# A change to a kernel

A Trainium2 kernel in raw Bass. Each change is traced through the code before it is run; then its result is given, and at the end why.

## The inputs

From the reference program:

~~~python
D_MODEL = 2048
BATCH = 1
SEQ = 512
DEPTH = 1
CTX_LEN = 256
GRID_W = 64
W_CONV = 1024
CONV_K = 3
SSM_H = 16
SSM_P = 64
W_SSM = 1024
SSM_G = W_SSM // SSM_H
W_FFT = 1024
FFT_GROUPS = 4
FFT_GW = W_FFT // FFT_GROUPS
N_BRANCH = 3
RMS_EPS = 1e-6
U_OFF = 4 * W_CONV
IN_WIDTH = 4 * W_CONV + 2 * W_SSM + 2 * W_FFT + N_BRANCH * D_MODEL
kernel_name = "hybrid_conv_s5_fnet_parallel_dit_block"
_drawn_inputs = setup_inputs
def setup_inputs(seed: int = 0) -> dict:
    key = jax.random.key(seed)
    ks = jax.random.split(key, 26)
    f32 = jnp.float32
    nrm = lambda k, shape, std: jax.random.normal(k, shape, f32) * std
    inp = {}
    inp['x'] = nrm(ks[0], (BATCH, SEQ, D_MODEL), 1.0)
    inp['c'] = nrm(ks[1], (BATCH, D_MODEL), 1.0)
    inp['ctx'] = nrm(ks[2], (BATCH, CTX_LEN, D_MODEL), 1.0)
    inp['c_ctx'] = nrm(ks[3], (D_MODEL,), 1.0)
    inp['w_ada'] = nrm(ks[4], (DEPTH, D_MODEL, 3 * D_MODEL), 0.5 * D_MODEL ** -0.5)
    inp['b_ada'] = nrm(ks[5], (DEPTH, 3 * D_MODEL), 0.01)
    inp['g_pre'] = 1.0 + nrm(ks[6], (DEPTH, D_MODEL), 0.02)
    inp['g_post'] = 1.0 + nrm(ks[7], (DEPTH, D_MODEL), 0.02)
    inp['w_in'] = nrm(ks[8], (DEPTH, D_MODEL, IN_WIDTH), D_MODEL ** -0.5)
    inp['conv_w'] = nrm(ks[9], (DEPTH, CONV_K, W_CONV), CONV_K ** -0.5)
    inp['ssm_lam_re'] = -0.5 + nrm(ks[10], (DEPTH, 2, SSM_G, SSM_P), 0.01)
    inp['ssm_lam_im'] = (math.pi * jnp.arange(SSM_P, dtype=f32)
                         + nrm(ks[11], (DEPTH, 2, SSM_G, SSM_P), 0.01))
    inp['ssm_log_dt'] = jax.random.uniform(ks[12], (DEPTH, 2, SSM_G), f32,
                                           minval=math.log(1e-3), maxval=math.log(1e-1))
    inp['ssm_b_re'] = nrm(ks[13], (DEPTH, 2, SSM_G, SSM_P, SSM_H), (2 * SSM_H) ** -0.5)
    inp['ssm_b_im'] = nrm(ks[14], (DEPTH, 2, SSM_G, SSM_P, SSM_H), (2 * SSM_H) ** -0.5)
    inp['ssm_c_re'] = nrm(ks[15], (DEPTH, 2, SSM_G, SSM_H, SSM_P), SSM_P ** -0.5)
    inp['ssm_c_im'] = nrm(ks[16], (DEPTH, 2, SSM_G, SSM_H, SSM_P), SSM_P ** -0.5)
    inp['ssm_d'] = nrm(ks[17], (DEPTH, W_SSM), 1.0)
    inp['glu_wa'] = nrm(ks[18], (DEPTH, W_SSM, W_SSM), W_SSM ** -0.5)
    inp['glu_wb'] = nrm(ks[19], (DEPTH, W_SSM, W_SSM), W_SSM ** -0.5)
    inp['fourier_w'] = nrm(ks[20], (DEPTH, W_FFT, W_FFT), W_FFT ** -0.5)
    inp['proj_a'] = nrm(ks[21], (DEPTH, W_CONV, D_MODEL), W_CONV ** -0.5)
    inp['proj_b'] = nrm(ks[22], (DEPTH, W_SSM, D_MODEL), W_SSM ** -0.5)
    inp['proj_c'] = nrm(ks[23], (DEPTH, W_FFT, D_MODEL), W_FFT ** -0.5)
    inp['w_out'] = nrm(ks[24], (DEPTH, D_MODEL, D_MODEL), D_MODEL ** -0.5)
    return inp
def setup_inputs(seed=0):
    import zlib
    import numpy as np
    out = dict(_drawn_inputs(seed))
    spreads = {}
    factors = {'ctx': 64.0,
     'c_ctx': 64.0,
     'b_ada': 4.727,
     'g_pre': 5.057,
     'g_post': 67.201,
     'ssm_lam_re': 64.0,
     'ssm_lam_im': 37.824,
     'ssm_log_dt': 44.936,
     'ssm_b_re': 55.168,
     'ssm_b_im': 54.864,
     'ssm_c_re': 54.632,
     'ssm_c_im': 52.896,
     'ssm_d': 4.103,
     'glu_wa': 3.598,
     'glu_wb': 5.848,
     'proj_b': 3.57,
     'fourier_w': 2.997,
     'proj_c': 2.998}
    for name, (base, spread) in spreads.items():
        noise = np.random.default_rng([zlib.crc32(name.encode()), seed]).standard_normal(out[name].shape)
        drawn = base * np.exp(spread * noise) if base else spread * noise
        out[name] = __import__('jax').numpy.asarray(drawn.astype(out[name].dtype))
    for name, factor in factors.items():
        out[name] = (out[name] * factor).astype(out[name].dtype)
    return out
~~~

## The kernel

This version passes the check below. Parts that the changes do not touch are left out, as marked.

~~~python
import math
import numpy as np
import concourse.bass as bass
from concourse import mybir
F32 = mybir.dt.float32
F32R = mybir.dt.float32r
I32 = mybir.dt.int32
ALU = mybir.AluOpType
ACT = mybir.ActivationFunctionType
D = 2048
T = 512
TC = 256
GRID = 64
W = 1024
H, P, G = 16, 64, 64
FG, FGW = 4, 256
EPS = 1e-6
KD, KW = D // 128, W // 128
TT, CT = T // 128, TC // 128
L = 8
NC, NX = TC // L, T // L
NQ = NC + NX
TU = TC + T
GB = 128 // H
NB = G // GB
PB = GB // 2
COL = dict(xa=0, ba=W, ca=2 * W, za=3 * W, u=4 * W, zb=5 * W, f=6 * W, zc=7 * W, gl=8 * W)
NSLOT = 4
TAB = 2 * (L + 1) * 2 * GB + 2 * 2 * GB * H
GC = 256
UNIT = 8
V_BADA, V_GPRE, V_CONV, V_C, V_CC, V_END = 0, 32, 48, 72, 88, 104
class Count:
    def __init__(self, eng, sem):
        self.eng, self.sem, self.n, self.added = eng, sem, 0, 0
    def add(self, ins):
        ins.then_inc(self.sem, 1)
        self.n = self.n + 1
        self.added += 1
        return self.n
    def wait(self, n=None):
        self.eng.wait_ge(self.sem, self.n if n is None else n)
    def link(self, ins):
        self.add(ins)
        self.wait()
def repeat(eng, n, body, counts=(), peel=0):
    starts = [c.n for c, _ in counts]
    if ROLLED:
        for i in range(peel):
            body(i)
        with eng.Fori(peel, n) as i:
            for (c, per), s in zip(counts, starts):
                c.n = i * per + s
                before = c.added
            body(i)
            assert all(c.added - before == per for c, per in counts)
        for (c, per), s in zip(counts, starts):
            c.n = s + n * per
    else:
        for i in range(n):
            body(i)
            for (c, per), s in zip(counts, starts):
                assert c.n == s + (i + 1) * per, (c.n, s, i, per)
ROLLED = True
def sl(i, size):
    return bass.ds(i * size, size)
def program(nc, x, c, ctx, c_ctx, w_ada, b_ada, g_pre, g_post, w_in, conv_w, lam_re, lam_im, log_dt,
# ... lines 68 to 70 left out
    glu_wa, glu_wb, fourier_w = glu_wa[0], glu_wb[0], fourier_w[0]
    proj_a, proj_b, proj_c, w_out = proj_a[0], proj_b[0], proj_c[0], w_out[0]
    base = [(nc.sbuf_base + 31) // 32 * 32]
    top = nc.sbuf_usable_end
    def at(name, shape, off, dt=F32):
        n = int(np.prod(shape[1:])) * 4
        assert off + n <= top, (name, off, n, top)
        return nc.alloc_sbuf_tensor_at(name, shape, dt, offset=off)
    class Region:
        def __init__(self, start):
            self.p = start
        def __call__(self, name, shape, dt=F32):
            t = at(name, shape, self.p, dt)
            self.p += int(np.prod(shape[1:])) * 4
            self.p = (self.p + 31) // 32 * 32
            return t
# ... lines 87 to 118 left out
    V = r("V", [128, 2, GB, L * H])
    t1 = r("t1", [128, GB * (L + 1) * H * 2])
    Cp = r("Cp", [128, 2, GB, (L + 1) * H])
    VT = r("VT", [128, 2, GB, 128])
    Z = at("Z", [128, 2, 2, PB, NQ], r.p - 2 * GB * 128 * 4)
    M = r("M", [128, GB, 128])
    Tl = r("Tl", [16, GB, 15 * H])
    U = r("U", [128, GB, NQ])
    S = r("S", [128, 2, 2, PB, NQ])
    PH = r("PH", [128, 2, 2, PB, NQ])
    X = r("X", [128, 2, PB, 2, NX])
# ... lines 130 to 162 left out
    ZN = r("ZN", [128, 7, 2, P])
# ... lines 164 to 168 left out
    fT = at("fT", [128, KW * T], abr_at)
# ... lines 170 to 172 left out
    dftt = at("dftt", [128, 2, TT, T], bal_at)
# ... lines 174 to 176 left out
    b2_at = r.p
    b2nd = r("b2nd", [128, KW, 2, T], F32R)
    yin = at("yin", [128, KW * T], b2_at + KW * T * 4)
    mlo = at("mlo", [128, KD, T], b2_at, F32R)
    hit = at("hit", [128, 4, T], r.p, F32R)
    gsig = r("gsig", [128, T])
    gtm1 = r("gtm1", [128, T])
    gtm2 = r("gtm2", [128, T])
    gt = r("gt", [128, T])
    dftw = r("dftw", [128, 2, 512])
    ssq = r("ssq", [128, 16])
    pp = at("pp", [128, TT, 512], r.p)
    gwt = r("gwt", [128, 4, GC])
    gacc = r("gacc", [128, GC])
    xr = at("xr", [128, TT, D], hx_at)
    Og = at("Og", [128, TT, D], hxl_at)
    r = Region(abr_at)
    GG = r("GG", [128, D])
    gpart = r("gpart", [128, D])
    grow = r("grow", [1, D])
    baro = r("baro", [1, D])
    gate_dram = nc.dram_tensor("gate_dram", (128, D), F32, kind="Internal").ap()
    tab_dram = nc.dram_tensor("tab_dram", (128, NB * TAB), F32, kind="Internal").ap()
    u_dram = nc.dram_tensor("u_dram", (128, NB * TU), F32, kind="Internal").ap()
    y_dram = nc.dram_tensor("y_dram", (128, NB * T), F32, kind="Internal").ap()
    ss = nc.alloc_psum_tensor("ss", [128, 4, 512], F32)
    ac = nc.alloc_psum_tensor("ac", [128, 4, 512], F32)
    sems = {}
    def sem(name):
        sems[name] = nc.alloc_semaphore(name)
        return sems[name]
    vec_in, x_in, ssm_in, b_in, ada_used = map(sem, ["vec_in", "x_in", "ssm_in", "b_in", "ada_used"])
    ada_in = [sem(f"ada_in{i}") for i in range(4)]
# ... lines 210 to 215 left out
    pw_tab, bb_done, var_done, rt_done, rs_done, y2_done = map(sem, "pw_tab bb_done var_done rt_done rs_done y2_done".split())
    y_done, h_ps, h_done = map(sem, ["y_done", "h_ps", "h_done"])
    ac_done = sem("ac_done")
    ac_free = [sem(f"ac_free{i}") for i in range(4)]
    (u_cur, ut_ps, ut_cp, u_ps, u_cp, v_done, vt_ps, vt_cp, s_ps, s_cp, k_ps, t_cp, t_add, cp_done, m_in,
     x_done, y_ps, yt_cp, yT_ps, y_pre, ph_done, xa_cp, sig_done, bc2) = map(sem, (
        "u_cur ut_ps ut_cp u_ps u_cp v_done vt_ps vt_cp s_ps s_cp k_ps t_cp t_add cp_done m_in "
        "x_done y_ps yt_cp yT_ps y_pre ph_done xa_cp sig_done bc2").split())
    u_out = [sem(f"u_out{i}") for i in range(2)]
    tab_out, tab_in, u_in, us_done, y_out, y_in, ht_done, hh_done = map(
        sem, "tab_out tab_in u_in us_done y_out y_in ht_done hh_done".split())
    w_hi, w_lo, hit_done, hl_done, hs_done, b2_done, ba_done, ml_done, o_free, gate_used, gate_out = map(
        sem, "w_hi w_lo hit_done hl_done hs_done b2_done ba_done ml_done o_free gate_used gate_out".split())
    a_done, gs_done, m_done, ge_in, ge_th, ge_done = map(sem, "a_done gs_done m_done ge_in ge_th ge_done".split())
    gl_sig, gl_done, pw_done, f_cp, p_cp, p_ps, f2_cp, dft_in, zc_sig, zc_done = map(
        sem, "gl_sig gl_done pw_done f_cp p_cp p_ps f2_cp dft_in zc_sig zc_done".split())
    gw_in = [sem(f"gw_in{i}") for i in range(4)]
    gb_ps, gg_done, gp_in, o_cp, sq_done, o_done, xr_in, out_s, gpr_ps = map(
        sem, "gb_ps gg_done gp_in o_cp sq_done o_done xr_in out_s gpr_ps".split())
    win = lambda col, n: [(w_in, 0, col, n), (w_in, 1024, col, n)]
    phases = []
    ph_u = (KW // 2, lambda i: [q for j in range(2) for q in win(COL["u"], (i, 2, j))])
    ph_conv = (NB, lambda i: [q for k in ("xa", "ca", "ba", "za") for q in win(COL[k], (i, 1, 0))])
    def ph_merge(branch, mat):
        return (KD // 4, lambda i: [q for j in range(4) for q in
                                    win(COL["gl"] + branch * D, (i, 4, j)) + [(mat, 0, 0, (i, 4, j))]])
    ph_glu = (KW // 4, lambda i: [q for j in range(4) for q in win(COL["zb"], (i, 4, j))
                                  + [(glu_wa, 0, 0, (i, 4, j)), (glu_wb, 0, 0, (i, 4, j))]])
    ph_f = (KW // 4, lambda i: [q for j in range(4) for q in win(COL["f"], (i, 4, j))])
    ph_fw = (KW // 4, lambda i: [q for j in range(4) for q in win(COL["zc"], (i, 4, j))
                                 + [(fourier_w, 0, 0, (i, 4, j))]])
    stream = [ph_u, ph_conv, ph_merge(0, proj_a), ph_glu, ph_merge(1, proj_b), ph_f, ph_fw, ph_merge(2, proj_c)]
    U0, A0 = [0], [0]
    ACCS = (4, 4, 8, 12, 8, 4, 8, 8)
    for (n, units), accs in zip(stream, ACCS):
        U0.append(U0[-1] + n * len(units(0)))
        A0.append(A0[-1] + n * accs)
    MIX = FG
    def freed(eng, k, i, a):
        eng.wait_ge(ac_free[a % 4], i * (ACCS[k] // 4) + ((A0[k] + a) // 4 + 1
                                                         + (MIX if k >= 6 and a % 4 < 2 else 0)))
    def unit(k, i, j):
        per = len(stream[k][1](0)) if k < 8 else 8
        return i * per + (U0[k] + j), (U0[k] + j) % NSLOT, \
            i * (per * 16 // NSLOT) + ((U0[k] + j) // NSLOT + 1) * 16
# ... lines 261 to 263 left out
    def _(sp):
        for rr, src in ((V_BADA, b_ada[0:1, 0:2 * D]), (V_GPRE, g_pre[0:1, :]), (V_CONV, conv_w),
                        (V_C, c[0:1, :]), (V_CC, c_ctx.rearrange("(a n) -> a n", a=1))):
            n = src.shape[0] * src.shape[1] // 128
            sp.dma_start(vrow[rr:rr + n, :], src.rearrange("a (r p) -> (a r) p", p=128)).then_inc(vec_in, 16)
        sp.dma_start(drow[:, :, :], ssm_d.rearrange("a (n h) -> (a n) h", h=H).unsqueeze(1).to_broadcast([G, L, H]))\
          .then_inc(vec_in, 16)
        def ada_unit(n):
            q, k = n // 4, n % 4
            col = D + q * 512 if q < 4 else (q - 4) * 512
            if n >= 4:
                sp.wait_ge(ada_used, n - 3)
            sp.dma_start(ring[:, n % 4], w_ada[k * 512:(k + 1) * 512, col:col + 512]
                         .rearrange("(k p) c -> p k c", p=128)).then_inc(ada_in[n % 4], 16)
        for n in range(2):
            ada_unit(n)
        for i, src in enumerate((lam_re, lam_im)):
            sp.dma_start(lam[:, i, :], src[0].rearrange("d g p -> (d g) p")).then_inc(ssm_in, 16)
        sp.dma_start(ldt[:, :], log_dt[0].rearrange("d (g a) -> (d g) a", a=1)).then_inc(ssm_in, 16)
        for n in range(2, 4):
# ... lines 284 to 288 left out
        for n in range(4, 32):
            ada_unit(n)
            if n < 8 or n % 2 == 0 and n < 20:
                dst, src, done = others.pop(0)
                sp.dma_start(dst, src).then_inc(done, 16)
        assert not others
        def gate_loads(br, i, j):
            if j == 0 and (br or not isinstance(i, int)):
                col = i * GC + (br * 4 - 1) * GC
                if not isinstance(col, int):
                    sp.compute_val(col * 4)
                sp.wait_ge(gate_used, i * KD + br * 4 * KD)
                sp.dma_start(gate_dram[:, bass.ds(i * GC + (br * 4 - 1) * GC, GC)], gacc[:, :]).then_inc(gate_out, 16)
            if j == 0 and br == 0 and isinstance(i, int):
                sp.wait_ge(a_done, NB)
                y_store(NB - 1)
                sp.wait_ge(y_out, 16 * L * NB)
                sp.wait_ge(y_ps, NB)
                sp.dma_start(yin[:, :], y_dram[:, :]).then_inc(y_in, 16)
            for r in range(4 * j, 4 * j + 4):
                if not isinstance(i, int):
                    sp.compute_val((i * GC + (2 * D + br * 4 * GC)) * 4)
                if br or not isinstance(i, int) or r > 3:
                    sp.wait_ge(gate_used, i * KD + (br * 4 * KD + r - 3))
                sp.dma_start(gwt[:, r % 4, :],
                             w_ada[r * 128:(r + 1) * 128, bass.ds(i * GC + (2 * D + br * 4 * GC), GC)])\
                    .then_inc(gw_in[r % 4], 16)
        def u_store(i, j):
            if not isinstance(i, int):
                sp.compute_val((i * 2 + j) * (TU * 4))
            sp.wait_ge(ac_free[2 * j], i + 1)
            sp.dma_start(u_dram[:, bass.ds((i * 2 + j) * TU, TU)], uS[:, j, :]).then_inc(u_out[j], 16)
        def tab_load(b):
            if not isinstance(b, int):
                sp.compute_val(b * (TAB * 4))
                sp.wait_ge(cp_done, b)
            sp.dma_start(tab[:, :], tab_dram[:, bass.ds(b * TAB, TAB)]).then_inc(tab_in, 16)
        def u_load(b):
            for l in range(L):
                if not isinstance(b, int):
                    sp.compute_val((b * TU + l * NQ) * 4)
                    sp.wait_ge(y_ps, b)
                    sp.wait_ge(us_done, b)
                sp.dma_start(U[H * l:H * l + H, :, :],
                             u_dram.rearrange("(g h) n -> h g n", h=H)[:, :, bass.ds(b * TU + l * NQ, NQ)])\
                    .then_inc(u_in, 16)
        def y_store(b):
            for l in range(L):
                if not isinstance(b, int):
                    sp.compute_val((b * T + l * NX) * 4)
                sp.wait_ge(y_pre, b + 1)
                sp.dma_start(y_dram.rearrange("(g h) n -> h g n", h=H)[:, :, bass.ds(b * T + l * NX, NX)],
                             ys[H * l:H * l + H, :, :]).then_inc(y_out, 16)
# ... lines 342 to 344 left out
        for src in (Ar[:, :, :], Ai[:, :, :]):
            for e in range(L + 1):
                sp.dma_start(tab_dram.rearrange("p (b n) -> p b n", n=TAB)[:, :, at_:at_ + 16],
                             src[:, e, :].rearrange("p (b n) -> p b n", n=16)).then_inc(tab_out, 16)
                at_ += 16
        for src in (B1, C1):
            sp.dma_start(tab_dram.rearrange("p (b n) -> p b n", n=TAB)[:, :, at_:at_ + 256],
                         src[:, :, :].rearrange("p (b c) h -> p b (c h)", c=16)).then_inc(tab_out, 16)
            at_ += 256
        for k, (turns, units) in enumerate(stream):
            per = len(units(0))
            def body(i):
                if k == 1 and not (isinstance(i, int) and i == 0):
                    tab_load(i)
                for j, (mat, row, col, (ii, m, jj)) in enumerate(units(i)):
                    u = i * per + (U0[k] + j)
                    s = (U0[k] + j) % NSLOT
                    cc = (ii * m + jj) * 128 + col
                    if not isinstance(cc, int):
                        sp.compute_val(cc * 4)
                    if not isinstance(u, int) or u >= NSLOT:
                        sp.wait_ge(w_used, u - (NSLOT - 1))
                    cc = (ii * m + jj) * 128 + col
                    sp.dma_start(wslot[:, s, :].rearrange("p (k c) -> p k c", k=UNIT),
                                 mat[row:row + 1024, bass.ds(cc, 128)]
                                 .rearrange("(k p) c -> p k c", p=128)).then_inc(w_in_s[s], 16)
                    if k == 0 and j % 2 and not (isinstance(i, int) and i == 0):
                        u_store(i - 1, j // 2)
                    if k == 1 and j == 1 and isinstance(i, int) and i == 0:
                        u_store(KW // 2 - 1, 0)
                        u_store(KW // 2 - 1, 1)
                        sp.wait_ge(tab_out, 16 * TAB_STORES)
                        for q in range(2):
                            sp.wait_ge(u_out[q], 8 * NB)
                        sp.wait_ge(w_used, U0[1])
                        tab_load(0)
                        u_load(0)
                    if k == 1 and j == 3 and not (isinstance(i, int) and i == 0):
                        u_load(i)
                        y_store(i - 1)
                    if k == 5 and j == 2 and isinstance(i, int):
                        sp.wait_ge(gate_used, D // GC * KD)
                        sp.dma_start(gate_dram[:, D - GC:D], gacc[:, :]).then_inc(gate_out, 16)
                    if k in (2, 4) and j % 3 == 2:
                        gate_loads(k // 2 - 1, i, j // 3)
            repeat(sp, turns, body, peel=(1 if k < 3 or k == 5 else 0))
            if k == 5:
                sp.wait_ge(w_used, U0[5])
                sp.dma_start(dftw[:, :, :], dft_w.rearrange("(k p) c -> p k c", p=128)).then_inc(dft_in, 16)
                sp.dma_start(dftt[:, :, :, :], dft_t.rearrange("a (k p) c -> p a k c", p=128)).then_inc(dft_in, 16)
        for cb in range(4):
            for j in range(8):
                u = U0[-1] + cb * 8 + j
                sp.wait_ge(w_used, u - (NSLOT - 1))
                sp.dma_start(wslot[:, u % NSLOT, :].rearrange("p (k c) -> p k c", k=2),
                             w_out[j * 256:(j + 1) * 256, cb * 512:(cb + 1) * 512]
                             .rearrange("(k p) c -> p k c", p=128)).then_inc(w_in_s[u % NSLOT], 16)
                if cb == 0 and j == 3:
                    sp.wait_ge(w_used, U0[-1])
                    sp.wait_ge(gate_out, 16 * (D // GC))
                    sp.dma_start(grow[0:1, :], g_post[0:1, :]).then_inc(gp_in, 16)
                    sp.dma_start(baro[0:1, :], b_ada[0:1, 2 * D:3 * D]).then_inc(gp_in, 16)
# ... lines 407 to 410 left out
        for t in range(TT):
            sp.wait_ge(o_done, t + 1)
            sp.dma_start(out[0, t * 128:(t + 1) * 128, :], Og[:, t, :]).then_inc(out_s, 16)
        sp.wait_ge(out_s, 16 * TT)
    @blk.gpsimd
    def _(pool):
# ... lines 417 to 423 left out
        for k in range(KD):
            pool.wait_ge(hh_done, k + 1)
            o = htmp[:, k % 2, :]
            g.tensor_tensor(hxl[:, k, :], o[:, 0:T], hxh[:, k, :].bitcast(F32), ALU.subtract)
            g.tensor_tensor(hcl[:, k, :], o[:, T:TU], hch[:, k, :].bitcast(F32), ALU.subtract).then_inc(h_done, 1)
        def lo(k, i, j):
            u, s, _ = unit(k, i, j)
            pool.wait_ge(w_hi, u + 1)
            g.tensor_tensor(wlo[:, s, :], wslot[:, s, :], whi[:, (U0[k] + j) % 2, :].bitcast(F32), ALU.subtract)\
                .then_inc(w_lo, 1)
# ... lines 434 to 468 left out
        def gate_tile(br, i, r):
            n = i * KD + (br * 4 * KD + r)
            pool.wait_ge(gw_in[r % 4], i * 64 + (br * 256 + r // 4 * 16 + 16))
            scale = cs[:, r, 0:1].to_broadcast([128, GC])
            if r == 0:
                if br or not isinstance(i, int):
                    pool.wait_ge(gate_out, i * 16 + br * 64)
                g.tensor_tensor(gacc[:, :], gwt[:, 0, :], scale, ALU.mult).then_inc(gate_used, 1)
            else:
                st.link(g.tensor_tensor(gwt[:, r % 4, :], gwt[:, r % 4, :], scale, ALU.mult))
                pool.wait_ge(gate_used, n)
                g.tensor_tensor(gacc[:, :], gacc[:, :], gwt[:, r % 4, :], ALU.add).then_inc(gate_used, 1)
        def merge_turn(k):
            def body(i):
                for j in range(4):
                    lo(k, i, 3 * j + 2)
                    lo(k, i, 3 * j + 3)
                    for r in (0, 1):
                        gate_tile(k // 2 - 1, i, 4 * j + r)
                    lo(k, i, 3 * j + 4)
                    for r in (2, 3):
                        gate_tile(k // 2 - 1, i, 4 * j + r)
            return body
# ... lines 492 to 505 left out
    def _(pe):
        mm, tr = nc.tensor.matmul, nc.tensor.transpose
# ... lines 508 to 512 left out
        def ada_half(h):
            for q in range(4 * h, 4 * h + 4):
                if q >= 4:
                    pe.wait_ge(row_cp, q - 3)
                for k in range(4):
                    n = 4 * q + k
                    pe.wait_ge(ada_in[n % 4], 16 * (n // 4 + 1))
                    for j in range(4):
                        last = mm(ac[0:2, q % 4, :], cs[:, 4 * k + j, :], ring[:, n % 4, j, :],
                                  start=(k == 0 and j == 0), stop=(k == 3 and j == 3))
                    last.then_inc(ada_used, 1)
        def cols_half(h):
            pe.wait_ge(row_cp, 4 * h + 4)
            for k in range(KD):
                n = h * KD + k
                last = tr(ss[:, 0, 2 * n:2 * n + 2], rows[:, n * 128:(n + 1) * 128], ident[0:2, 0:2])
            last.then_inc(col_ps, 1)
# ... lines 530 to 564 left out
        def product(k, i, j, nu, a, rhs):
            bank = a % 4
            mix = MIX if k >= 6 and bank < 2 else 0
            if A0[k] + a >= 4 or not isinstance(i, int) or i:
                pe.wait_ge(ac_free[bank], i * (ACCS[k] // 4) + ((A0[k] + a) // 4 + mix))
            for v in range(nu):
                u, s, arrived = unit(k, i, j + v)
                h = (U0[k] + j + v) % 2
                pe.wait_ge(w_hi, u + 1)
                for q in range(UNIT):
                    w = whi[:, h, q * 128:(q + 1) * 128]
                    xh, xl = rhs(v * UNIT + q)
                    mm(ac[:, bank, :], w, xh, start=(v == 0 and q == 0), stop=False)
                    mm(ac[:, bank, :], w, xl, start=False, stop=False)
                pe.wait_ge(w_lo, u + 1)
                for q in range(UNIT):
                    last = mm(ac[:, bank, :], wlo[:, s, q * 128:(q + 1) * 128], rhs(v * UNIT + q)[0],
                              start=False, stop=(v == nu - 1 and q == UNIT - 1))
                last.then_inc(w_used, 1)
# ... lines 584 to 648 left out
        repeat(pe, NB, conv_turn, peel=1)
        def merge(k, ready):
            def body(i):
                for j in range(4):
                    product(k, i, 3 * j, 2, 2 * j, xs_of)
                    if j == 0:
                        pe.wait_ge(*ready)
                    product(k, i, 3 * j + 2, 1, 2 * j + 1, ba_of)
            repeat(pe, KD // 4, body)
        merge(2, (hs_done, KW))
        def glu_turn(i):
            for j in range(4):
                product(3, i, 4 * j, 2, 3 * j, xs_of)
                if j == 0:
                    pe.wait_ge(b2_done, KW)
                for w in range(2):
                    product(3, i, 4 * j + 2 + w, 1, 3 * j + 1 + w, b2_of)
        repeat(pe, KW // 4, glu_turn)
        merge(4, (ba_done, KW))
        def f_turn(i):
            for j in range(4):
                product(5, i, 2 * j, 2, j, xs_of)
        repeat(pe, KW // 4, f_turn)
        for a in range(4):
            freed(pe, 5, 1, a)
        pe.wait_ge(dft_in, 32)
        for gr in range(FG):
            for t in range(TT):
                if gr:
                    pe.wait_ge(p_cp, 4 * (gr - 1) + t + 1)
                for q in range(2):
                    kk = 2 * gr + q
                    last = mm(ss[:, t, :], fT[:, kk * T + t * 128:kk * T + (t + 1) * 128], dftw[:, q, :],
                              start=(q == 0), stop=(q == 1))
                last.then_inc(p_ps, 1)
            pe.wait_ge(p_cp, 4 * gr + 4)
            for wt in range(2):
                n = 2 * gr + wt
                pe.wait_ge(ac_free[n % 2], A0[6] // 4 + n // 2)
                for t in range(TT):
                    for a in range(2):
                        last = mm(ac[:, n % 2, :], pp[:, t, a * 256 + wt * 128:a * 256 + (wt + 1) * 128],
                                  dftt[:, a, t, :], start=(t == 0 and a == 0), stop=(t == 3 and a == 1))
                last.then_inc(pw_done, 1)
        def fw_turn(i):
            for j in range(4):
                product(6, i, 3 * j, 2, 2 * j, xs_of)
                if j == 0:
                    pe.wait_ge(ac_free[0], A0[6] // 4 + MIX)
                    pe.wait_ge(ac_free[1], A0[6] // 4 + MIX)
                product(6, i, 3 * j + 2, 1, 2 * j + 1, b2_of)
        repeat(pe, KW // 4, fw_turn)
        merge(7, (ba_done, 2 * KW))
        for cb in range(4):
            acc = (ac, ss)[cb % 2]
            if cb == 1:
                pe.wait_ge(gg_done, 2)
            for j in range(8):
                u, s, _ = unit(8, cb, j)
# ... lines 708 to 711 left out
                for t in range(TT):
                    if j == 0 and cb == 0:
                        pe.wait_ge(ac_free[t], A0[8] // 4 + (MIX if t < 2 else 0))
                    if j == 0 and cb > 1:
                        pe.wait_ge(o_free, 4 * (cb - 2) + t + 1)
# ... lines 717 to 738 left out
    def _(act):
        st = Count(act, act_s)
        a = nc.scalar.activation
        cp = lambda o, i, scale=1.0: nc.scalar.activation(o, i, ACT.Copy, scale=scale)
        act.wait_ge(vec_cp, 1)
        a(small[:, 0:32], vecs[:, V_C:V_END], ACT.Sigmoid).then_inc(sg_done, 1)
        def rows_half(h):
            for q in range(4 * h, 4 * h + 4):
                act.wait_ge(ada_used, 4 * q + 4)
                cp(rows[:, q * 512:(q + 1) * 512], ac[0:2, q % 4, :]).then_inc(row_cp, 1)
        rows_half(0)
        act.wait_ge(p0_ps, 2)
# ... lines 751 to 775 left out
        def hi(k, i, j):
            u, s, arrived = unit(k, i, j)
            if k or j > 1 or not isinstance(i, int) or i:
                act.wait_ge(w_used, u - 1)
            act.wait_ge(w_in_s[s], arrived)
            cp(whi[:, (U0[k] + j) % 2, :], wslot[:, s, :]).then_inc(w_hi, 1)
# ... lines 782 to 788 left out
        def u_turn(i):
            for j in range(2):
                hi(0, i, 2 * j + 2)
                hi(0, i, 2 * j + 3)
                act.wait_ge(w_used, i * 4 + (2 * j + 2))
                if not (isinstance(i, int) and i == 0):
                    act.wait_ge(u_out[j], i * 16)
                places = lambda q: q.rearrange("p (c l) -> p l c", l=L)
                o = uS[:, j, :].rearrange("p (l c) -> p l c", c=NQ)
                cp(o[:, :, 0:NC], places(ac[:, 2 * j + 1, 0:TC])).then_inc(ac_free[2 * j + 1], 1)
                act.wait_ge(ac_free[2 * j + 1], i + 1)
                cp(o[:, :, NC:NQ], places(ac[:, 2 * j, :])).then_inc(ac_free[2 * j], 1)
# ... lines 801 to 862 left out
        repeat(act, NB, conv_turn, peel=1)
        act.wait_ge(cp_done, NB)
        act.wait_ge(a_done, NB)
        for n in range(KW):
            if n >= 4:
                act.wait_ge(hl_done, n - 3)
            cp(hit[:, n % 4, :], Abr[:, sl(n, T)]).then_inc(hit_done, 1)
        act.wait_ge(hl_done, KW)
        def merge(k):
            def body(i):
                for j in range(4):
                    hi(k, i, 3 * j + 2)
                    hi(k, i, 3 * j + 3)
                    act.wait_ge(w_used, i * 12 + (U0[k] + 3 * j + 2))
                    if j:
                        freed(act, k, i, 2 * j - 1)
                    elif not isinstance(i, int) or i:
                        freed(act, k, i - 1, 7)
                    a(gsig[:, :], ac[:, (2 * j) % 4, :], ACT.Sigmoid).then_inc(ac_free[(2 * j) % 4], 1)
                    hi(k, i, 3 * j + 4)
                    if k == 2 and j % 2:
                        act.wait_ge(ge_in, i * 2 + (j + 1) // 2)
                        a(gtm1[:, :], gtm1[:, :], ACT.Tanh, scale=math.sqrt(2.0 / math.pi)).then_inc(ge_th, 1)
            repeat(act, KD // 4, body, peel=1)
        merge(2)
        def glu_turn(i):
            for j in range(4):
                hi(3, i, 4 * j + 2)
                hi(3, i, 4 * j + 3)
                act.wait_ge(w_used, i * 16 + (U0[3] + 4 * j + 2))
                if j or not isinstance(i, int) or i:
                    act.wait_ge(gl_done, i * 4 + j)
                a(gsig[:, :], ac[:, (3 * j) % 4, :], ACT.Sigmoid).then_inc(gl_sig, 1)
                hi(3, i, 4 * j + 4)
                hi(3, i, 4 * j + 5)
                act.wait_ge(w_used, i * 16 + (U0[3] + 4 * j + 4))
                a(gtm1[:, :], ac[:, (3 * j + 2) % 4, :], ACT.Sigmoid).then_inc(ac_free[(3 * j + 2) % 4], 1)
        freed(act, 2, 3, 7)
        act.wait_ge(b2_done, KW)
        repeat(act, KW // 4, glu_turn, peel=1)
        act.wait_ge(gl_done, 8)
        merge(4)
        def f_turn(i):
            for j in range(4):
                hi(5, i, 2 * j + 2)
                hi(5, i, 2 * j + 3)
                act.wait_ge(w_used, i * 8 + (U0[5] + 2 * j + 2))
                cp(fT[:, bass.ds(i * (4 * T) + j * T, T)], ac[:, j, :]).then_inc(ac_free[j], 1)
        repeat(act, KW // 4, f_turn)
        act.wait_ge(gate_out, 16 * (D // GC))
        for gr in range(FG):
            for t in range(TT):
                act.wait_ge(p_ps, 4 * gr + t + 1)
                if gr:
                    act.wait_ge(pw_done, 2 * gr)
                cp(pp[:, t, :], ss[:, t, :]).then_inc(p_cp, 1)
        def fw_turn(i):
            for j in range(4):
                hi(6, i, 3 * j + 2)
                hi(6, i, 3 * j + 3)
                act.wait_ge(w_used, i * 12 + (U0[6] + 3 * j + 2))
                if j:
                    freed(act, 6, i, 2 * j - 2)
                elif not isinstance(i, int) or i:
                    freed(act, 6, i - 1, 6)
                a(gsig[:, :], ac[:, (2 * j) % 4, :], ACT.Sigmoid).then_inc(zc_sig, 1)
                hi(6, i, 3 * j + 4)
        freed(act, 4, 3, 7)
        repeat(act, KW // 4, fw_turn, peel=1)
        freed(act, 6, 1, 6)
        merge(7)
        for cb in range(4):
            for j in range(2, 10):
                if cb * 8 + j < 32:
                    hi(8, cb, j)
            if cb == 0:
                act.wait_ge(ml_done, KD)
# ... lines 940 to 951 left out
    def _(dve):
        st = Count(dve, dve_s)
        v = nc.vector
        tt, ts_, stt, cpy = v.tensor_tensor, v.tensor_scalar, v.scalar_tensor_tensor, v.tensor_copy
        link = st.link
        st.link(v.memset(small[:, :], 0.0))
        dve.wait_ge(vec_ps, 1)
        cpy(dtab[:, :], ss[:, 1, 0:G])
        cpy(vecs[:, :], ss[:, 0, 0:V_END]).then_inc(vec_cp, 1)
        dve.wait_ge(vec_cp, 1)
        dve.wait_ge(sg_done, 1)
        tt(cs[:, :, :].rearrange("p k two -> p two k"), vecs[:, V_C:V_END].rearrange("p (two k) -> p two k", two=2),
           small[:, 0:32].rearrange("p (two k) -> p two k", two=2), ALU.mult).then_inc(cs_done, 1)
        MAGIC = 1.5 * 2.0 ** 23
        def nearest(o, i, scale):
            link(ts_(o, i, scale, MAGIC, ALU.mult, ALU.add))
            link(ts_(o, o, MAGIC, None, ALU.subtract))
# ... lines 969 to 1025 left out
        def square(re, im, s, t):
            link(tt(s, re, re, ALU.mult))
            link(tt(t, im, im, ALU.mult))
            link(tt(im, re, im, ALU.mult))
            link(tt(re, s, t, ALU.subtract))
            link(ts_(im, im, 2.0, None, ALU.mult))
# ... lines 1032 to 1083 left out
        def rsqrt(n, rt):
            dve.wait_ge(rt_done, rt)
            s40, s46, s52 = small[:, 40:40 + n], small[:, 46:46 + n], small[:, 52:52 + n]
            link(v.reciprocal(s52, s46))
            link(tt(s46, s52, s52, ALU.mult))
            link(tt(s46, s46, s40, ALU.mult))
            link(ts_(s46, s46, -0.5, 1.5, ALU.mult, ALU.add))
            return tt(s52, s52, s46, ALU.mult)
# ... lines 1092 to 1110 left out
        def powers(dst, A, e0, n, rev, b, d, T1, T2, tmp):
            shape = [128, GB, n, H]
            cols = slice(d * 8, d * 8 + 8)
            es = slice(e0, e0 + n)
            br, bi = (A_[:, es, cols].rearrange("p e g -> p g e").unsqueeze(3).to_broadcast(shape) for A_ in A)
            o = dst.rearrange("p g (m h) -> p g m h", h=H)
            if rev:
                o, tmp = o[:, :, ::-1, :], tmp[:, :, ::-1, :]
            w1, w2 = (q.unsqueeze(2).to_broadcast(shape) for q in (T1, T2))
            tt(o, br, w1, ALU.mult)
            return tt(tmp, bi, w2, ALU.mult), o
        def conv_turn(b):
# ... lines 1123 to 1185 left out
            P_, S_ = (lambda ri: g3(PH[:, ri])[:, :, w]), (lambda ri: g3(S[:, ri])[:, :, w])
# ... lines 1187 to 1208 left out
            dve.wait_ge(sig_done, b + 1)
            tt(cy[:, :], cy[:, :], ac[:, 2, :], ALU.mult).then_inc(ac_free[2], 1)
            tt(sg[:, :], sg[:, :], ac[:, 3, :], ALU.mult).then_inc(ac_free[3], 1)
            freed(dve, 1, b, 2)
            freed(dve, 1, b, 3)
# ... lines 1214 to 1228 left out
        dve.wait_ge(y_ps, NB)
        dve.wait_ge(m_in, 128 * NB)
        dve.wait_ge(y_out, 16 * L * NB)
        for n in range(KW):
            src = Abr[:, sl(n, T)]
            dve.wait_ge(hit_done, n + 1)
            tt(bal[:, n, :], src, hit[:, n % 4, :].bitcast(F32), ALU.subtract).then_inc(hl_done, 1)
            cpy(bah[:, n, :], src).then_inc(hs_done, 1)
        dve.wait_ge(y_in, 16)
        def split(hi, lo):
            link(cpy(hi, gt[:, :]))
            return tt(lo, gt[:, :], hi.bitcast(F32), ALU.subtract)
        by_place = lambda q: q.rearrange("p (c l) -> p l c", l=L)
        def gelu_in(b):
            y = yin[:, bass.ds(b * T, T)].rearrange("p (l c) -> p l c", c=NX)
            o = by_place(gtm1[:, :])
            link(tt(o, y, y, ALU.mult))
            link(ts_(gtm1[:, :], gtm1[:, :], 0.044715, 1.0, ALU.mult, ALU.add))
            tt(o, o, y, ALU.mult).then_inc(ge_in, 1)
        def gelu_out(b):
            y = yin[:, bass.ds(b * T, T)].rearrange("p (l c) -> p l c", c=NX)
            dve.wait_ge(ge_th, b + 1)
            link(stt(by_place(gt[:, :]), by_place(gtm1[:, :]), 1.0, y, ALU.add, ALU.mult))
            link(ts_(gt[:, :], gt[:, :], 0.5, None, ALU.mult))
            o = b2nd[:, bass.ds(b, 1), :, :].rearrange("p a h t -> p (a h) t")
            split(o[:, 0, :], o[:, 1, :]).then_inc(b2_done, 1)
        def merge(k, br):
            def body(i):
                for j in range(4):
                    o = mT[:, bass.ds(i * (4 * T) + j * T, T)]
                    freed(dve, k, i, 2 * j)
                    dve.wait_ge(w_used, i * 12 + (U0[k] + 3 * j + 3))
                    free = ac_free[(2 * j + 1) % 4]
                    if br and (j or not isinstance(i, int) or i):
                        dve.wait_ge(m_done, i * 4 + (16 * (br - 1) + j))
                    tt(o if br == 0 else gtm2[:, :], ac[:, (2 * j + 1) % 4, :], gsig[:, :], ALU.mult)\
                        .then_inc(free, 1)
                    if br == 0 and j % 2:
                        gelu_in(i * 2 + j // 2)
                        gelu_out(i * 2 + j // 2)
                    if br:
                        freed(dve, k, i, 2 * j + 1)
                        tt(o if br == 1 else gt[:, :], o, gtm2[:, :], ALU.add).then_inc(m_done, 1)
                    if br == 2:
                        dve.wait_ge(m_done, i * 4 + (16 + j + 1))
                        n = bass.ds(i * 4 + j, 1)
                        split(mhi[:, n, :].rearrange("p a t -> p (a t)"),
                              mlo[:, n, :].rearrange("p a t -> p (a t)")).then_inc(ml_done, 1)
            repeat(dve, KD // 4, body, [(st, (10, 0, 4)[br])])
# ... lines 1278 to 1280 left out
        def glu_turn(i):
            for j in range(4):
                za, wa, wb = ((3 * j + q) % 4 for q in range(3))
                dve.wait_ge(gl_sig, i * 4 + (j + 1))
                dve.wait_ge(w_used, i * 16 + (U0[3] + 4 * j + 4))
                tt(gtm2[:, :], ac[:, za, :], gsig[:, :], ALU.mult).then_inc(ac_free[za], 1)
                freed(dve, 3, i, 3 * j + 2)
                tt(gtm1[:, :], ac[:, wa, :], gtm1[:, :], ALU.mult).then_inc(ac_free[wa], 1)
                freed(dve, 3, i, 3 * j)
                freed(dve, 3, i, 3 * j + 1)
                tt(gt[:, :], gtm1[:, :], gtm2[:, :], ALU.mult).then_inc(gl_done, 1)
                dve.wait_ge(gl_done, i * 4 + (j + 1))
                n = bass.ds(i * 4 + j, 1)
                split(bah[:, n, :].rearrange("p a t -> p (a t)"),
                      bal[:, n, :].rearrange("p a t -> p (a t)")).then_inc(ba_done, 1)
        repeat(dve, KW // 4, glu_turn, [(st, 4)])
        merge(4, 1)
        for n in range(2 * FG):
            dve.wait_ge(pw_done, n + 1)
            link(cpy(b2nd[:, n, 0, :], ac[:, n % 2, :]))
            tt(b2nd[:, n, 1, :], ac[:, n % 2, :], b2nd[:, n, 0, :].bitcast(F32), ALU.subtract)\
                .then_inc(ac_free[n % 2], 1)
        def fw_turn(i):
            for j in range(4):
                zc, fw = (2 * j) % 4, (2 * j + 1) % 4
                dve.wait_ge(zc_sig, i * 4 + (j + 1))
                tt(gtm2[:, :], ac[:, zc, :], gsig[:, :], ALU.mult).then_inc(ac_free[zc], 1)
                freed(dve, 6, i, 2 * j)
                dve.wait_ge(w_used, i * 12 + (U0[6] + 3 * j + 3))
                tt(gt[:, :], ac[:, fw, :], gtm2[:, :], ALU.mult).then_inc(ac_free[fw], 1)
                freed(dve, 6, i, 2 * j + 1)
                n = bass.ds(i * 4 + j, 1)
                split(bah[:, n, :].rearrange("p a t -> p (a t)"),
                      bal[:, n, :].rearrange("p a t -> p (a t)")).then_inc(ba_done, 1)
# ... lines 1315 to 1317 left out
        dve.wait_ge(gb_ps, 1)
        cpy(GG[:, :], flat).then_inc(gg_done, 1)
        dve.wait_ge(gg_done, 1)
        dve.wait_ge(gpr_ps, 1)
# ... lines 1322 to 1332 left out
        link(rsqrt(4, 2))
        dve.wait_ge(o_free, 4 * TT)
        dve.wait_ge(xr_in, 64)
        for t in range(TT):
            stt(Og[:, t, :], Og[:, t, :], small[:, 52 + t:53 + t], xr[:, t, :], ALU.mult, ALU.add).then_inc(o_done, 1)
    block.__exit__(None, None, None)
CONV_STEPS = 9
TAB_STORES = 2 * (L + 1) + 2
NAMES = ['x', 'c', 'ctx', 'c_ctx', 'w_ada', 'b_ada', 'g_pre', 'g_post', 'w_in', 'conv_w', 'ssm_lam_re',
         'ssm_lam_im', 'ssm_log_dt', 'ssm_b_re', 'ssm_b_im', 'ssm_c_re', 'ssm_c_im', 'ssm_d', 'glu_wa', 'glu_wb',
         'fourier_w', 'proj_a', 'proj_b', 'proj_c', 'w_out']
def fourier_tables():
    k = np.arange(FGW)
    w = 2 * np.pi * (np.outer(k, k) % FGW) / FGW
    dft_w = np.concatenate([np.cos(w), np.sin(w)], 1) / np.sqrt(FGW)
    k = np.arange(T)
    w = 2 * np.pi * (np.outer(k, k) % T) / T
    dft_t = np.stack([np.cos(w), -np.sin(w)]) / np.sqrt(T)
    return dft_w.astype(np.float32), dft_t.astype(np.float32)
def kernel(**inputs):
    import concourse.bacc as bacc
    from concourse.bass_utils import run_bass_kernel_spmd
    nc = bacc.Bacc("TRN2", target_bir_lowering=False, num_devices=1)
    dft_w, dft_t = fourier_tables()
# ... lines 1357 to 1360 left out
    for name, a in arrays.items():
        args.append(nc.dram_tensor(name, a.shape, mybir.dt.from_np(a.dtype), kind="ExternalInput").ap())
    args.append(nc.dram_tensor("out", (1, T, D), F32, kind="ExternalOutput").ap())
# ... lines 1364 to 1367 left out
~~~

## The check

Each version is built for the chip and then run in the instruction-level simulator with its race detector on. The run must end, and the outputs must be finite and agree with the reference within bounds. A version can fail by a data race, a semaphore race, a deadlock, NaN or inf, wrong values, a read of memory that it has not written, or a refusal by the build. The simulator fills memory that was never written with NaN and refuses most reads of bytes that still belong to an earlier tile.

## Change 1, to the kernel above

~~~diff
--- before.py
+++ after.py
@@ -48,6 +48,8 @@
     if ROLLED:
         for i in range(peel):
             body(i)
+        if peel == n:
+            return
         with eng.Fori(peel, n) as i:
             for (c, per), s in zip(counts, starts):
                 c.n = i * per + s
@@ -183,9 +185,10 @@
     gtm1 = r("gtm1", [128, T])
     gtm2 = r("gtm2", [128, T])
     gt = r("gt", [128, T])
-    dftw = r("dftw", [128, 2, 512])
+    dftw = r("dftw", [128, 2, FGW])
+    p128 = r("p128", [128, TT, 128])
     ssq = r("ssq", [128, 16])
-    pp = at("pp", [128, TT, 512], r.p)
+    pp = at("pp", [128, 2, TT, FGW], r.p)
     gwt = r("gwt", [128, 4, GC])
     gacc = r("gacc", [128, GC])
     xr = at("xr", [128, TT, D], hx_at)
@@ -197,6 +200,7 @@
     baro = r("baro", [1, D])
     gate_dram = nc.dram_tensor("gate_dram", (128, D), F32, kind="Internal").ap()
     tab_dram = nc.dram_tensor("tab_dram", (128, NB * TAB), F32, kind="Internal").ap()
+    fw_dram = nc.dram_tensor("fw_dram", (W, W), F32, kind="Internal").ap()
     u_dram = nc.dram_tensor("u_dram", (128, NB * TU), F32, kind="Internal").ap()
     y_dram = nc.dram_tensor("y_dram", (128, NB * T), F32, kind="Internal").ap()
     ss = nc.alloc_psum_tensor("ss", [128, 4, 512], F32)
@@ -222,6 +226,8 @@
         "u_cur ut_ps ut_cp u_ps u_cp v_done vt_ps vt_cp s_ps s_cp k_ps t_cp t_add cp_done m_in "
         "x_done y_ps yt_cp yT_ps y_pre ph_done xa_cp sig_done bc2").split())
     u_out = [sem(f"u_out{i}") for i in range(2)]
+    fw_out = sem("fw_out")
+    zeroed, y128_ps, mix_done = map(sem, ["zeroed", "y128_ps", "mix_done"])
     tab_out, tab_in, u_in, us_done, y_out, y_in, ht_done, hh_done = map(
         sem, "tab_out tab_in u_in us_done y_out y_in ht_done hh_done".split())
     w_hi, w_lo, hit_done, hl_done, hs_done, b2_done, ba_done, ml_done, o_free, gate_used, gate_out = map(
@@ -243,7 +249,7 @@
                                   + [(glu_wa, 0, 0, (i, 4, j)), (glu_wb, 0, 0, (i, 4, j))]])
     ph_f = (KW // 4, lambda i: [q for j in range(4) for q in win(COL["f"], (i, 4, j))])
     ph_fw = (KW // 4, lambda i: [q for j in range(4) for q in win(COL["zc"], (i, 4, j))
-                                 + [(fourier_w, 0, 0, (i, 4, j))]])
+                                 + [(fw_dram, 0, 0, (i, 4, j))]])
     stream = [ph_u, ph_conv, ph_merge(0, proj_a), ph_glu, ph_merge(1, proj_b), ph_f, ph_fw, ph_merge(2, proj_c)]
     U0, A0 = [0], [0]
     ACCS = (4, 4, 8, 12, 8, 4, 8, 8)
@@ -388,7 +394,14 @@
                     if k in (2, 4) and j % 3 == 2:
                         gate_loads(k // 2 - 1, i, j // 3)
             repeat(sp, turns, body, peel=(1 if k < 3 or k == 5 else 0))
+            if k in (1, 2, 3, 4):
+                r0 = (k - 1) * FGW
+                sp.dma_start(fw_dram[r0:r0 + 129, :], fourier_w[r0:r0 + 129, :]).then_inc(fw_out, 16)
+                sp.dma_start(fw_dram[r0 + 129:r0 + FGW, :].rearrange("r (a c) -> a r c", a=2),
+                             fourier_w[r0 + 129:r0 + FGW, :].rearrange("r (a c) -> a r c", a=2)[:, ::-1, :])\
+                    .then_inc(fw_out, 16)
             if k == 5:
+                sp.wait_ge(fw_out, 32 * FG)
                 sp.wait_ge(w_used, U0[5])
                 sp.dma_start(dftw[:, :, :], dft_w.rearrange("(k p) c -> p k c", p=128)).then_inc(dft_in, 16)
                 sp.dma_start(dftt[:, :, :, :], dft_t.rearrange("a (k p) c -> p a k c", p=128)).then_inc(dft_in, 16)
@@ -672,30 +685,36 @@
         for a in range(4):
             freed(pe, 5, 1, a)
         pe.wait_ge(dft_in, 32)
-        for gr in range(FG):
+        def channels(gr):
+            if gr >= 2:
+                pe.wait_ge(p_cp, gr - 1)
+            pair = ss[:, gr % 2 * 2:gr % 2 * 2 + 2, :].rearrange("p b (t c) -> p (b t) c", c=FGW)
             for t in range(TT):
-                if gr:
-                    pe.wait_ge(p_cp, 4 * (gr - 1) + t + 1)
                 for q in range(2):
                     kk = 2 * gr + q
-                    last = mm(ss[:, t, :], fT[:, kk * T + t * 128:kk * T + (t + 1) * 128], dftw[:, q, :],
+                    last = mm(pair[:, t, :], fT[:, kk * T + t * 128:kk * T + (t + 1) * 128], dftw[:, q, :],
                               start=(q == 0), stop=(q == 1))
-                last.then_inc(p_ps, 1)
-            pe.wait_ge(p_cp, 4 * gr + 4)
-            for wt in range(2):
-                n = 2 * gr + wt
-                pe.wait_ge(ac_free[n % 2], A0[6] // 4 + n // 2)
+            last.then_inc(p_ps, 1)
+        channels(0)
+        for gr in range(FG):
+            if gr + 1 < FG:
+                channels(gr + 1)
+            pe.wait_ge(p_cp, gr + 1)
+            if gr == FG - 1:
                 for t in range(TT):
-                    for a in range(2):
-                        last = mm(ac[:, n % 2, :], pp[:, t, a * 256 + wt * 128:a * 256 + (wt + 1) * 128],
-                                  dftt[:, a, t, :], start=(t == 0 and a == 0), stop=(t == 3 and a == 1))
+                    last = mm(ss[:, 0, :], p128[:, t, :], dftt[:, 0, t, :], start=(t == 0), stop=(t == TT - 1))
+                last.then_inc(y128_ps, 1)
+            for a in range(2):
+                pe.wait_ge(ac_free[a], A0[6] // 4 + gr)
+                for t in range(TT):
+                    last = mm(ac[:, a, :], pp[:, gr % 2, t, a * 128:(a + 1) * 128], dftt[:, a, t, :],
+                              start=(t == 0), stop=(t == TT - 1))
                 last.then_inc(pw_done, 1)
         def fw_turn(i):
             for j in range(4):
                 product(6, i, 3 * j, 2, 2 * j, xs_of)
                 if j == 0:
-                    pe.wait_ge(ac_free[0], A0[6] // 4 + MIX)
-                    pe.wait_ge(ac_free[1], A0[6] // 4 + MIX)
+                    pe.wait_ge(mix_done, 1)
                 product(6, i, 3 * j + 2, 1, 2 * j + 1, b2_of)
         repeat(pe, KW // 4, fw_turn)
         merge(7, (ba_done, 2 * KW))
@@ -910,12 +929,21 @@
                 cp(fT[:, bass.ds(i * (4 * T) + j * T, T)], ac[:, j, :]).then_inc(ac_free[j], 1)
         repeat(act, KW // 4, f_turn)
         act.wait_ge(gate_out, 16 * (D // GC))
-        for gr in range(FG):
-            for t in range(TT):
-                act.wait_ge(p_ps, 4 * gr + t + 1)
-                if gr:
-                    act.wait_ge(pw_done, 2 * gr)
-                cp(pp[:, t, :], ss[:, t, :]).then_inc(p_cp, 1)
+        act.wait_ge(zeroed, 1)
+        freed(act, 4, 3, 7)
+        for gr in range(FG + 1):
+            if gr < FG:
+                act.wait_ge(p_ps, gr + 1)
+                if gr >= 2:
+                    act.wait_ge(pw_done, 2 * gr - 2)
+                half = ss[:, gr % 2 * 2:gr % 2 * 2 + 2, :].rearrange("p b (t c) -> p (b t) c", c=FGW)
+                cp(pp[:, gr % 2, :, 0:128], half[:, :, 0:128])
+                cp(pp[:, gr % 2, :, 129:FGW], half[:, :, 129:FGW])
+                cp(p128[:, :, 32 * gr:32 * gr + 1], half[:, :, 128:129]).then_inc(p_cp, 1)
+            if gr:
+                act.wait_ge(pw_done, 2 * gr - 1)
+                act.wait_ge(ac_free[1], A0[6] // 4 + gr - 1)
+                cp(gsig[:, :], ac[:, 0, :]).then_inc(ac_free[0], 1)
         def fw_turn(i):
             for j in range(4):
                 hi(6, i, 3 * j + 2)
@@ -927,7 +955,7 @@
                     freed(act, 6, i - 1, 6)
                 a(gsig[:, :], ac[:, (2 * j) % 4, :], ACT.Sigmoid).then_inc(zc_sig, 1)
                 hi(6, i, 3 * j + 4)
-        freed(act, 4, 3, 7)
+        act.wait_ge(ac_free[1], A0[6] // 4 + MIX)
         repeat(act, KW // 4, fw_turn, peel=1)
         freed(act, 6, 1, 6)
         merge(7)
@@ -1235,9 +1263,9 @@
             tt(bal[:, n, :], src, hit[:, n % 4, :].bitcast(F32), ALU.subtract).then_inc(hl_done, 1)
             cpy(bah[:, n, :], src).then_inc(hs_done, 1)
         dve.wait_ge(y_in, 16)
-        def split(hi, lo):
-            link(cpy(hi, gt[:, :]))
-            return tt(lo, gt[:, :], hi.bitcast(F32), ALU.subtract)
+        def split(hi, lo, src=gt[:, :]):
+            link(cpy(hi, src))
+            return tt(lo, src, hi.bitcast(F32), ALU.subtract)
         by_place = lambda q: q.rearrange("p (c l) -> p l c", l=L)
         def gelu_in(b):
             y = yin[:, bass.ds(b * T, T)].rearrange("p (l c) -> p l c", c=NX)
@@ -1295,11 +1323,25 @@
                       bal[:, n, :].rearrange("p a t -> p (a t)")).then_inc(ba_done, 1)
         repeat(dve, KW // 4, glu_turn, [(st, 4)])
         merge(4, 1)
-        for n in range(2 * FG):
-            dve.wait_ge(pw_done, n + 1)
-            link(cpy(b2nd[:, n, 0, :], ac[:, n % 2, :]))
-            tt(b2nd[:, n, 1, :], ac[:, n % 2, :], b2nd[:, n, 0, :].bitcast(F32), ALU.subtract)\
-                .then_inc(ac_free[n % 2], 1)
+        v.memset(p128[:, :, :], 0.0)
+        dve.wait_ge(dft_in, 32)
+        dve.wait_ge(gate_out, 16 * (D // GC))
+        v.memset(pp[:, :, :, 128:129].rearrange("p a t c -> p (a t) c"), 0.0).then_inc(zeroed, 1)
+        for gr in range(FG):
+            dve.wait_ge(ac_free[0], A0[6] // 4 + gr + 1)
+            dve.wait_ge(pw_done, 2 * gr + 2)
+            link(tt(gt[:, :], ac[:, 1, :], gsig[:, :], ALU.add))
+            tt(gtm2[:, :], gsig[:, :], ac[:, 1, :], ALU.subtract).then_inc(ac_free[1], 1)
+            split(b2nd[:, 2 * gr, 0, :], b2nd[:, 2 * gr, 1, :])
+            dve.wait_ge(ac_free[1], A0[6] // 4 + gr + 1)
+            link(split(b2nd[:, 2 * gr + 1, 0, :], b2nd[:, 2 * gr + 1, 1, :], gtm2[:, :]))
+        dve.wait_ge(y128_ps, 1)
+        for gr in range(FG):
+            link(cpy(gt[0:1, :], ss[32 * gr:32 * gr + 1, 0, :]))
+            last = split(b2nd[0:1, 2 * gr + 1, 0, :], b2nd[0:1, 2 * gr + 1, 1, :], gt[0:1, :])
+            if gr < FG - 1:
+                link(last)
+        last.then_inc(mix_done, 1)
         def fw_turn(i):
             for j in range(4):
                 zc, fw = (2 * j) % 4, (2 * j + 1) % 4
@@ -1344,7 +1386,7 @@
 def fourier_tables():
     k = np.arange(FGW)
     w = 2 * np.pi * (np.outer(k, k) % FGW) / FGW
-    dft_w = np.concatenate([np.cos(w), np.sin(w)], 1) / np.sqrt(FGW)
+    dft_w = np.concatenate([np.cos(w)[:, 0:FGW // 2 + 1], np.sin(w)[:, 1:FGW // 2]], 1) / np.sqrt(FGW)
     k = np.arange(T)
     w = 2 * np.pi * (np.outer(k, k) % T) / T
     dft_t = np.stack([np.cos(w), -np.sin(w)]) / np.sqrt(T)
~~~

### Trace

1. The hunks, in order.
- `repeat`: returns early when `peel == n`.
- SBUF: `dftw` becomes [128,2,256]; new `p128` [128,4,128]; `pp` becomes [128,2,4,256], still over `gwt`/`gacc`.
- New DRAM `fw_dram`; semaphores `fw_out`, `zeroed`, `y128_ps`, `mix_done`.
- `ph_fw` loads from `fw_dram`.
- SP: two DRAM-to-DRAM copies after phases 1 to 4; `wait_ge(fw_out, 128)` after phase 5.
- PE: `channels` into `ss` bank pairs; a `p128` matmul into `ss[:,0]`; position products into `ac[:,0]`, `ac[:,1]`; `fw_turn` waits on `mix_done`.
- ACT: three copies per group, `gsig` from `ac[:,0]`, new `ac_free[1]` waits.
- DVE: `split` takes `src`; two memsets; sum and difference into `b2nd`; row 0 patched from `ss[32*gr]`.
- `dft_w`: 129 cosine and 127 sine columns.

2. Early return and space. Every printed `peel=1` loop has n of at least 2, so the return is not taken there. `dftw` loses 2·256·4 = 2048 bytes and `p128` adds 4·128·4 = 2048, so `ssq` and `pp` keep their offsets. `pp` is 2·4·256·4 = 8192 bytes, as was 4·512·4.

3. Row order of `fw_dram`. With A = Σ Ct·(f·cos) and B = Σ −St·(f·sin), Y[k] = A_k + B_k and Y[256−k] = A_k − B_k. `pp` columns 0..127 hold cos 0..127; column 128+k holds sin k, and column 128 is zeroed. So `gt = ac1 + gsig` gives Y[0..127] in `b2nd[2gr]`. `gtm2 = gsig - ac1` gives, at partition p ≥ 1, Y[256−p] in `b2nd[2gr+1]`, and partition 0 is patched to Y[128]. The matching weight rows must be `fw_dram[r0+128+p] = fourier_w[r0+256-p]`: row r0+129 takes r0+255, and row r0+255 takes r0+129.

4. Does the copy produce that? The destination is `fw_dram[r0+129:r0+256].rearrange("r (a c) -> a r c", a=2)`, shape [2,127,512]. The source has the same view with `[:, ::-1, :]`, which reverses r. Destination r=0 receives source r=126, row r0+255. Rows r0..r0+128 are copied straight, so row 128 meets Y[128]. The mapping is right. The last dim is a contiguous 512 elements, 254 descriptors over k=2 engines. On a negative step in a middle DRAM dim the Trainium skill does not say; this is an open build risk. Count: 4 phases × 2 × 16 = 128 = `32 * FG`, waited before the phase 6 loads. No cast: both tensors are F32.

5. `channels`. Group 0 writes banks 0,1 (t=0,1 in bank 0 at columns 0 and 256; t=2,3 in bank 1). Each t finishes q=0,1 before the next `start`, which clears bits and not data, so the earlier half stands. Matmuls complete in program order per the Trainium skill's "PSUM — Partial Sum Buffer", so one `p_ps` increment covers all eight. `channels(2)` waits `p_cp >= 1`, `channels(3)` waits `p_cp >= 2`: the bank pair's previous group. `p_cp` sits on the third ACT copy only; the two before it carry no increment. Is their completion covered? The ScalarE queue is strict FIFO and an engine-attached update fires at completion; the three copies write disjoint columns, so no same-engine hazard arises among them. The `y128` matmul writes bank 0 after `p_cp >= 4`, when all four groups are copied.

6. `pp` reuse. ACT at gr=2 waits `pw_done >= 2` (group 0's two products), at gr=3 `>= 4`. PE reads `pp[gr%2]` after `p_cp >= gr+1`. Columns 0:128, 128 and 129:256 are all written. The memset of column 128 waits `gate_out >= 128`, as ACT does, so `gwt` and `gacc` are finished. `p128` lies at old `dftw` bytes 2048..4095, now outside the `dftw` load; ACT's writes into it follow `zeroed`, which is the later DVE instruction.

7. Counts on `ac_free`. A0 = 0, 16, 48, 80, 104, 136, 144, so `A0[6]//4` = 36. PE at gr=0 waits 36 on both. ACT at gr=1 waits `pw_done >= 1` and `ac_free[1] >= 36`, then raises `ac_free[0]` to 37. DVE at gr=0 waits `ac_free[0] >= 37` and `pw_done >= 2`, then raises `ac_free[1]` to 37. PE at gr=1 waits 37 on both. ACT at gr=2 waits `pw_done >= 3` and `ac_free[1] >= 37`, so `gsig` has been read by both DVE ops (the first is linked). Last trip: ACT gr=4 waits 7 and 39, giving 40; DVE gives 40 = 36 + `MIX`. ACT's wait for 40 protects `gsig` before `fw_turn`. `freed(act, 4, 3, 7)` orders the first `gsig` write after merge 4.

8. Deadlock? ACT gr=0 needs `p_ps 1` and `zeroed`. `zeroed` needs `dft_in`, which SP issues after its phase 5 loop and `fw_out`; none of that depends on the mix. PE at gr=1 issues `channels(2)` (needs `p_cp 1`), then needs `p_cp 2` and `ac_free[0]` 37, both from ACT gr=1, which needs `p_ps 2`, `pw_done 1` and `ac_free[1]` 36, the last already met. At gr=3 PE needs `p_cp 4` from ACT gr=3, needing `pw_done 4`, already given. The chain closes.

9. DVE neighbours at entry. `gt` is first written after `ac_free[0] >= 37`; its last reader, glu's `split`, raised `ba_done`, which PE waited before work that leads to `pw_done`. `gtm2` was last read by merge 4's `tt(o, o, gtm2, add).then_inc(m_done, 1)`, 16th increment. Does DVE wait for it before `tt(gtm2, gsig, ac1)`? No wait on `m_done >= 16` precedes it. The removed block held links before `fw_turn` rewrote `gtm2`; now `link(tt(gt ...))` stands directly before the write. That link waits for a later DVE instruction on the in-order queue, which closes the write-after-read.

10. DVE inside the loop. The first `split`'s subtract is unlinked and reads `gt`; the linked second `split` follows before `gt` is rewritten. `gtm2` is read after `ac_free[1] >= 37+gr`, its own writer's increment. In the patch, `ss[96:97]` starts on a quadrant boundary, the output is partition 0, and the `split` inputs both start at partition 0. The final subtract raises `mix_done` unlinked, and `fw_turn` next writes `gtm2`, then `gt` after `freed(dve, 6, 0, 0)`, a wait on that later DVE instruction. `yin` under `b2nd` was consumed before `b2_done`.

11. Dtypes. `b2nd` hi is written through `cpy`, as F32R, and read back by bitcast. All new matmul operands are F32. Later users of `ss` are left out (lines 717 to 738, 1315 to 1317); PE passes `mix_done` before them.

12. Weighing. Values, counts and bank turns agree. The riskiest new access is the rewrite of `gtm2` after merge 4, closed by `link(tt(gt[:, :], ac[:, 1, :], gsig[:, :], ALU.add))`. The reversed DMA and the two copies without increments remain lesser risks. The forecast is a pass.

Verdict before the run: it passes the check (chance of passing: 62 in 100).

### Result

The version passed the check.

## Why change 1 passed

A near version failed with a data race:

~~~text
RaceCondition: Single-core race (core 0)
READ(gacc_138) without proper synchronization with prior op WRITE(pp_136) which is DVE instruction #848, but this READ is only synchronized with DVE instructions through #845. The current op is SDMA packets on HWDGE queue of SP (qSPDynamicHW) engines 0,1,2,3,4,5,6,7,8,9,10,11,12,13,14,15 (#579 on engine 0).
Prior Instruction I-9807 : DVE Memset wait:S[gate_out]>=128 out=[dt.float32@pp_136_set+128:[[2048, 128], [256, 8]]] mode=Const constant=0  update:S[zeroed]++1
[cut]
~~~

From that version to this one:

~~~diff
--- before.py
+++ after.py
@@ -689,9 +689,9 @@
             if gr >= 2:
                 pe.wait_ge(p_cp, gr - 1)
-            h = gr % 2 * FGW
+            pair = ss[:, gr % 2 * 2:gr % 2 * 2 + 2, :].rearrange("p b (t c) -> p (b t) c", c=FGW)
             for t in range(TT):
                 for q in range(2):
                     kk = 2 * gr + q
-                    last = mm(ss[:, t, h:h + FGW], fT[:, kk * T + t * 128:kk * T + (t + 1) * 128], dftw[:, q, :],
+                    last = mm(pair[:, t, :], fT[:, kk * T + t * 128:kk * T + (t + 1) * 128], dftw[:, q, :],
                               start=(q == 0), stop=(q == 1))
             last.then_inc(p_ps, 1)
@@ -937,5 +937,5 @@
                 if gr >= 2:
                     act.wait_ge(pw_done, 2 * gr - 2)
-                half = ss[:, :, gr % 2 * FGW:gr % 2 * FGW + FGW]
+                half = ss[:, gr % 2 * 2:gr % 2 * 2 + 2, :].rearrange("p b (t c) -> p (b t) c", c=FGW)
                 cp(pp[:, gr % 2, :, 0:128], half[:, :, 0:128])
                 cp(pp[:, gr % 2, :, 129:FGW], half[:, :, 129:FGW])
@@ -1325,4 +1325,5 @@
         merge(4, 1)
         v.memset(p128[:, :, :], 0.0)
+        dve.wait_ge(dft_in, 32)
         dve.wait_ge(gate_out, 16 * (D // GC))
         v.memset(pp[:, :, :, 128:129].rearrange("p a t c -> p (a t) c"), 0.0).then_inc(zeroed, 1)
~~~

The weak place is `v.memset(pp[:, :, :, 128:129]...)`. `pp` overlays `gwt` (bytes 0..4095) and `gacc` (4096..5119), and one zeroed word lies at 4·1024+512 = 4608, inside `gacc`.

In the near version the memset waited only for `gate_out>=128`, and the message shows an SP store reading `gacc` after it. The printed lines suggest eight stores (3+4+1 = 8, and 16·8 = 128), so a further one exists. Likely the store under `k == 5 and j == 2 and isinstance(i, int)` is also issued on the single rolled trip i=1; how `Fori` treats that trip is not printed. The ids fit: at i=1 SP waits `w_used >= U0[5]+7`, which follows merge 4's last multiply (likely #845), and the add, the `p128` memset and the `pp` memset (#848) come next.

`dve.wait_ge(dft_in, 32)` closes it. SP issues both 128-partition DFT loads after the phase 5 loop, on the same queue. The rule comes from the Trainium skill's "DMA: Bandwidth & Descriptors": within one queue of one engine, a later descriptor's completion means an earlier one has finished reading; a 128-partition transfer uses all 16 engines. In the earlier kernel, ACT's `pp` writes had this cover through `p_ps`, which PE raises after `pe.wait_ge(dft_in, 32)`. On a chip: not run.

The trace in hindsight. The pass was forecast rightly, but the trace credited the closing of the real risk to the wrong line. Step 6 is false: "waits `gate_out >= 128` ... so `gwt` and `gacc` are finished". The message shows a read of `gacc` after that wait was met; the closing line is `dve.wait_ge(dft_in, 32)`, which step 8 used only for deadlock. Step 12 is false in "The riskiest new access is the rewrite of `gtm2`"; it is the `pp` memset over `gacc`. The row mapping (steps 3, 4) and the counts 36 to 40 (step 7) recount correctly. The result settles, for build and simulator only, the reversed DMA and the two copies without increments. Step 11 rested on left-out lines.

To carry over. When a new write lands early in a buffer that overlays a DMA source, count every DMA that can read those bytes, including ones guarded by `isinstance(i, int)` in a peeled or single-trip loop, against the value waited for. Check also which indirect wait protected the earlier writers of that overlay and whether the new writer has it.
